# A change to a kernel

A Trainium2 kernel in raw Bass. Each change is traced through the code before it is run; then its result is given, and at the end why.

## The inputs

From the reference program:

~~~python
D_MODEL = 1024
BATCH = 1
SEQ = 256
DEPTH = 2
CTX_LEN = 256
GRID_W = 64
N_MOD = 9
D_FF = 2816
NORM_EPS = 1e-6
ATT_HEADS = 8
ATT_KV_HEADS = 2
ATT_GROUP = ATT_HEADS // ATT_KV_HEADS
ATT_HD = 128
WINDOW = 128
ATT_BLOCK = 128
ROPE_THETA = 10000.0
ML_HEADS = 4
ML_HD = 256
ML_CHUNK = 64
GDN_HEADS = 8
GDN_HD = 128
GDN_CHUNK = 64
CONV_K = 5
N_BRANCH = 3
ATT_Q_W = ATT_HEADS * ATT_HD
ATT_KV_W = ATT_KV_HEADS * ATT_HD
ML_W = ML_HEADS * ML_HD
GDN_W = GDN_HEADS * GDN_HD
IN_SPLITS = (ATT_Q_W, ATT_KV_W, ATT_KV_W, ML_W, ML_W, ML_W, ML_W, 2 * ML_HEADS, 2 * ML_HEADS,
             GDN_W, GDN_W, GDN_W, GDN_W, 2 * GDN_HEADS, 2 * GDN_HEADS, N_BRANCH * D_MODEL)
N_IN = ATT_Q_W + 2 * ATT_KV_W + 4 * ML_W + 4 * ML_HEADS + 4 * GDN_W + 4 * GDN_HEADS + N_BRANCH * D_MODEL
CTX_OUTPUT_ONLY_PARTS = (0, 3, 6, 9, 12, 15)
kernel_name = 'hybrid_gated_parallel_mixer_dit_trunk'
~~~

The reference program's inputs, by name, type and shape:

~~~text
x: float32 [1, 256, 1024]
c: float32 [1, 1024]
ctx: float32 [1, 256, 1024]
c_ctx: float32 [1024]
w_ada: float32 [2, 1024, 9216]
b_ada: float32 [2, 9216]
norm_w: float32 [2, 3, 1024]
ffn_w_gate: float32 [2, 2, 1024, 2816]
ffn_w_up: float32 [2, 2, 1024, 2816]
ffn_w_down: float32 [2, 2, 2816, 1024]
w_in: float32 [2, 1024, 12848]
attn_qk_norm: float32 [2, 2, 128]
attn_sink: float32 [2, 8]
ml_i_bias: float32 [2, 2, 4]
ml_f_bias: float32 [2, 2, 4]
ml_norm_w: float32 [2, 4, 256]
gdn_conv_w: float32 [2, 3, 5, 1024]
gdn_a_log: float32 [2, 2, 8]
gdn_dt_bias: float32 [2, 2, 8]
gdn_norm_w: float32 [2, 128]
w_branch: float32 [2, 3, 1024, 1024]
w_out: float32 [2, 1024, 1024]
~~~

## The kernel

This version passes the check below. Parts that the changes do not touch are left out, as marked.

~~~python
from contextlib import contextmanager
import numpy as np
import concourse.bass as bass
from concourse import mybir
F32 = mybir.dt.float32
F32R = mybir.dt.float32r
BF16 = mybir.dt.bfloat16
ALU = mybir.AluOpType
ACT = mybir.ActivationFunctionType
AX = mybir.AxisListType
P = 128
DEPTH, D, DFF, NMOD = 2, 1024, 2816, 9
KT = D // P
FT = DFF // P
CTX, SEQ = 256, 256
T = CTX + SEQ
# ... lines 17 to 22 left out
GH = 8
CONV_K = 5
# ... lines 25 to 35 left out
LEVELS = (1, 2, 4, 8, 16, 32, 64)
# ... lines 37 to 43 left out
    def __init__(self, sem, per, times, credit=0):
        self.sem, self.per, self.times, self.credit = sem, per, times, credit
    def n(self, run, turn, j):
        return turn * self.per + (run * self.times * self.per + j + 1 + self.credit)
class Chain:
    def __init__(self, eng, sem):
        self.eng, self.sem, self.count, self.turn = eng, sem, 0, None
# ... lines 51 to 71 left out
def weight_jobs(w_gates, w_gate, w_up, w_down, w_in, w_branch, w_out):
    jobs = {}
    for step in STEPS:
# ... lines 75 to 81 left out
        elif kind == "gates":
            jobs[step] = [Job(1, [(w_gates[l], 0, KT, P * j, 0) for j in range(2)])]
        elif kind == "gdn":
            jobs[step] = [Job(GH, [(w_in[l], 0, KT, OFF[c], P) for c in (9, 10, 11, 12)])]
        elif kind == "mlstm":
            jobs[step] = [Job(MH, [(w_in[l], 0, KT, OFF[c] + P * t, MT * P) for c in (3, 4, 5, 6) for t in range(MT)])]
        elif kind == "attn":
# ... lines 89 to 91 left out
        elif kind == "merge":
# ... lines 93 to 96 left out
        elif kind == "out":
# ... lines 98 to 101 left out
def trunk_kernel(nc, tokens, smalls, consts, levels, w_ada, w_gates, w_gate, w_up, w_down, w_in, w_branch,
# ... lines 103 to 106 left out
    def place(name, shape, dt, where=None):
        size = int(np.prod(shape[1:])) * (2 if dt == BF16 else 4)
# ... lines 109 to 114 left out
    H = place("H", [P, KT * T], F32)
# ... lines 116 to 135 left out
    sq = place("sq", [P, KT, T], F32, a)
    rms = place("rms", [P, T], F32, a)
# ... lines 138 to 161 left out
    PAD = CONV_K // 2
# ... lines 163 to 171 left out
    conv_w = place("conv_w", [P, 3 * CONV_K], F32, a)
# ... lines 173 to 179 left out
    inv = place("inv", [P, 2, NB, P], F32, a)
    inv_t = place("inv_t", [P, 2, NB, P], F32, a)
    prod = place("prod", [P, 2, NB, P], F32, a)
# ... lines 183 to 214 left out
    bank = [nc.alloc_psum_tensor(f"bank{i}", [P, 512], F32) for i in range(8)]
    def event(name, per, times, credit=0):
        return Event(nc.alloc_semaphore(name), per, times, credit)
# ... lines 218 to 235 left out
    nmul_done = event("nmul_done", KT, 1)
    nmod_done = event("nmod_done", KT, 1)
    xn_ready = event("xn_ready", KT, 1)
# ... lines 239 to 242 left out
    gate_act = event("gate_act", 6, 1)
    gate_dve = event("gate_dve", 3, 1)
    gate_pe = event("gate_pe", 2, 1)
    pad_zeroed = event("pad_zeroed", 1, 1)
    conv_filled = event("conv_filled", 3, GH, credit=1)
    conv_done = event("conv_done", 3, GH, credit=3)
    conv_silu = event("conv_silu", 3, GH)
    g_filled = event("g_filled", 1, GH)
    g_gate_done = event("g_gate_done", 1, GH)
    qk_sq = event("qk_sq", 2, GH)
    qk_ss = event("qk_ss", 2, GH)
    qk_var = event("qk_var", 2, GH)
    qk_rms = event("qk_rms", 2, GH)
    qk_ready = event("qk_ready", 2, GH)
    tok_t = event("tok_t", 2, GH)
    tok_ready = event("tok_ready", 2, GH)
    kk_done = event("kk_done", 2, GH)
    pick_ready = event("pick_ready", 2, GH)
    gam_row = event("gam_row", 2, GH)
    exp_gam = event("exp_gam", 2, GH)
    arg_ready = event("arg_ready", 2, GH)
    decay_done = event("decay_done", 2, GH)
    l_ready = event("l_ready", 2, GH)
    l_turned = event("l_turned", 2, GH)
    a_ready = event("a_ready", 2, GH)
    inv0_ready = event("inv0_ready", 2, GH)
    inv0_turned = event("inv0_turned", 2, GH)
    inv0_copied = event("inv0_copied", 2, GH)
    NL = len(LEVELS) - 1
# ... lines 272 to 279 stand in the diff
    v_new_done = event("v_new_done", 2 * NB, GH)
    v_new_ready = event("v_new_ready", 2 * NB, GH)
    ds_done = event("ds_done", 2 * (NB - 1), GH)
    state_ready = event("state_ready", 2 * (NB - 1), GH)
    o_done = event("o_done", 2, GH)
    o_first = event("o_first", 1, GH)
    o_both = event("o_both", 1, GH)
    o_sq = event("o_sq", 1, GH)
    o_ss = event("o_ss", 1, GH)
    o_var = event("o_var", 1, GH)
    o_rms = event("o_rms", 1, GH)
    head_done = event("head_done", 1, GH, credit=1)
    m_filled = event("m_filled", 8, MH, credit=8)
    m_vt = event("m_vt", MT, MH)
    m_vt_ready = event("m_vt_ready", MT, MH, credit=MT)
    m_picked = event("m_picked", 2, MH)
    m_kq = event("m_kq", 3, MH)
    m_rows = event("m_rows", 2, MH)
    m_arg = event("m_arg", 2, MH)
    m_exp = event("m_exp", 2, MH)
    m_weighted = event("m_weighted", 2, MH)
    m_num = event("m_num", 2, MH)
    m_abs = event("m_abs", 2, MH)
    m_added = event("m_added", 2, MH, credit=2)
    m_sq = event("m_sq", 1, MH)
    m_ss = event("m_ss", 1, MH)
# ... lines 306 to 359 left out
    def joined(d, sb):
        out = []
        for t0, t1, _ in sorted(reach(d, sb)):
# ... lines 363 to 381 left out
    def _(sp):
# ... lines 383 to 385 left out
        sp.dma_start(H[:, :].rearrange("p (k t) -> p k t", k=KT),
# ... lines 387 to 394 left out
        def load(u, turn_units, i, unit):
            w, row, kn, col, step = unit
# ... lines 397 to 404 left out
        for step in STEPS:
            for n, job in enumerate(jobs[step]):
                u0, m = first_unit[step, n], len(job.units)
                start = 0
                if job.turns == 1 or u0 < 4:
                    for j, unit in enumerate(job.units):
                        load(u0 + j, m, 0, unit)
                    start = 1
                if start < job.turns:
                    with sp.Fori(start, job.turns) as i:
                        for j, unit in enumerate(job.units):
                            load(u0 + j, m, i, unit)
        sp.wait_ge(stream_ready.sem, stream_ready.n(len([s for s in STEPS if s[0] == "norm"]) - 1, 0, KT - 1))
        sp.dma_start(out.rearrange("(k p) t -> p k t", p=P),
                     H[:, :].rearrange("p (k t) -> p k t", k=KT)[:, :, CTX:T]).then_inc(out_done, 16)
        sp.wait_ge(out_done, 16)
    @blk.gpsimd
    def _(pool):
        def split(u, turn_units, i, kn):
# ... lines 424 to 432 left out
            nc.gpsimd.tensor_tensor(w_lo[:, u % 2, 0:n], raw[:, u % 4, 0:n], w_hi[:, u % 2, 0:n].bitcast(F32),
                                    ALU.subtract).then_inc(split_done, 1)
        def split_job(step, n, start=0):
            job, u0 = jobs[step][n], first_unit[step, n]
            m = len(job.units)
            if job.turns == 1 or u0 < 2:
                for j, unit in enumerate(job.units):
                    split(u0 + j, m, 0, unit[2])
                start = 1
            if start < job.turns:
                with pool.Fori(start, job.turns) as i:
                    for j, unit in enumerate(job.units):
                        split(u0 + j, m, i, unit[2])
# ... lines 446 to 459 left out
        for step in STEPS:
            kind, l, p = step
            if kind == "gdn":
# ... lines 463 to 465 left out
                with pool.Fori(0, GH - 1) as h:
# ... lines 467 to 470 left out
                    level_blocks(l, h, range(1, NL))
                level_blocks(l, GH - 1, range(NL))
# ... lines 473 to 476 left out
    def _(pe):
        mm = nc.tensor.matmul
        def unit(u, i, m, kn, dst, hi, lo, start=True, stop=True, rows=None):
            rows = range(kn) if rows is None else rows
            if rows[0] == 0:
                pe.wait_ge(split_done, m * i + (u + 1))
            for k in rows:
                wh, wl = w_hi[:, u % 2, P * k:P * k + P], w_lo[:, u % 2, P * k:P * k + P]
                mm(dst, wh, hi(k), start=start and k == 0, stop=False)
                mm(dst, wh, lo(k), start=False, stop=False)
                last = mm(dst, wl, hi(k), start=False, stop=stop and k == kn - 1)
            if rows[-1] == kn - 1:
                last.then_inc(unit_done, 1)
        def xh(k):
            return xn_hi[:, k, :]
        def xl(k):
            return xn_lo[:, k, :]
        def ada():
            pe.wait_ge(dma_small, 64)
            pe.wait_ge(cond_done.sem, 1)
            for l in range(DEPTH):
                for n in range(NMOD * 2):
                    g = l * NMOD * 2 + n
                    pe.wait_ge(dma_wide[g % NWIDE], 16 * (g // NWIDE + 1))
                    for k in range(KT):
                        last = mm(bank[l][0:ADA_M, :], cond_at[:, k, ADA_M - 2 - 2 * n:2 * ADA_M - 2 - 2 * n],
                                  wide[g % NWIDE][:, k, :], start=n == 0 and k == 0,
                                  stop=n == NMOD * 2 - 1 and k == KT - 1)
                    last.then_inc(ada_done.sem, 1)
            for l in range(DEPTH):
                pe.wait_ge(ada_copied.sem, ada_copied.n(0, 0, l))
                for t in range(4):
                    last = nc.tensor.transpose(bank[2 + l][:, ADA_M * t:ADA_M * t + ADA_M],
                                               ada_rows[0:ADA_M, l, P * t:P * t + P], ident[0:ADA_M, 0:ADA_M])
                last.then_inc(ada_turned.sem, 1)
        def norm(l, j):
            r = norm_run(l, j)
            for k in range(KT):
                pe.wait_ge(sq_done.sem, sq_done.n(r, 0, k))
                last = mm(bank[7][:, :], ones, sq[:, k, :], start=k == 0, stop=k == KT - 1)
            last.then_inc(ss_done.sem, 1)
# ... lines 518 to 529 stand in the diff
            with pe.Fori(0, 2) as i:
                for j in range(4):
                    pe.wait_ge(res_done.sem, res_done.n(r, i, j - 2))
                    for c, (k0, kn) in enumerate(DOWN_CUTS):
                        unit(u0 + 3 * j + c, i, 12, kn, bank[4 + j % 2][:, :],
                             lambda k: hid_hi[:, T * (k0 + k):T * (k0 + k) + T],
                             lambda k: hid_lo[:, T * (k0 + k):T * (k0 + k) + T],
                             start=c == 0, stop=c == 2)
        def gates(step, l):
# ... lines 539 to 546 stand in the diff
            last.then_inc(gate_pe.sem, 1)
            for b in range(NB):
                last = nc.tensor.transpose(bank[3][:, P * b:P * b + P], rows_m[:, P * b:P * b + P], ident)
            last.then_inc(gate_pe.sem, 1)
        def gdn_project(l, h, j, u, i, rows=range(KT)):
            if rows[0] == 0:
                if j == 0:
                    pe.wait_ge(conv_filled.sem, conv_filled.n(l, h, -1))
                elif j == 1:
                    pe.wait_ge(g_filled.sem, g_filled.n(l, h, -1))
                else:
                    pe.wait_ge(conv_filled.sem, conv_filled.n(l, h, j - 2))
            unit(u + j, i, 4, KT, bank[j % 2][:, :], xh, xl, rows=rows)
        def gdn_squares(l, h):
            for j in range(2):
                pe.wait_ge(qk_sq.sem, qk_sq.n(l, h, j))
                mm(bank[2 + j][:, :], ones, conv[:, j, :], start=True, stop=True).then_inc(qk_ss.sem, 1)
        def gdn_head(l, h, u0, more):
            q_t, k_t, v_t = qk_n[:, 0, :], qk_n[:, 1, :], qkv[:, 2, :]
            def blocks(b):
                return slice(P * b, P * b + P)
            def project(j, k0, k1):
                if more:
                    gdn_project(l, h + 1, j, u0 + 4, h, range(k0, k1))
            pe.wait_ge(qk_ready.sem, qk_ready.n(l, h, 0))
            for b in range(NB):
                last = nc.tensor.transpose(bank[3][:, blocks(b)], k_t[:, blocks(b)], ident)
            last.then_inc(tok_t.sem, 1)
            for d in range(2):
                pe.wait_ge(pick_ready.sem, pick_ready.n(l, h, d))
                mm(bank[4 + 2 * d][:, :], pick[:, d, :], rows_m[:, :], start=True,
# ... lines 578 to 580 left out
            for b in range(NB):
                last = nc.tensor.transpose(bank[2][:, blocks(b)], v_t[:, blocks(b)], ident)
            last.then_inc(tok_t.sem, 1)
            pe.wait_ge(qk_ready.sem, qk_ready.n(l, h, 1))
            for j, x in enumerate((k_t, q_t)):
                pe.wait_ge(tok_ready.sem, tok_ready.n(l, h, j))
                for b in range(NB):
                    last = mm(bank[3 - j][:, blocks(b)], k_t[:, blocks(b)], x[:, blocks(b)], start=True, stop=True)
                last.then_inc(kk_done.sem, 1)
                if j == 0:
                    project(0, 0, 4)
            for d in range(2):
                pe.wait_ge(l_ready.sem, l_ready.n(l, h, d))
                for b in range(NB):
                    last = nc.tensor.transpose(bank[5 + 2 * d][:, blocks(b)], prod[:, d, b, :], ident)
                last.then_inc(l_turned.sem, 1)
            project(0, 4, KT)
            project(1, 0, KT)
            for d in range(2):
                pe.wait_ge(inv0_ready.sem, inv0_ready.n(l, h, d))
                for b in range(NB):
                    last = nc.tensor.transpose(bank[4 + 2 * d][:, blocks(b)], inv[:, d, b, :], ident)
                last.then_inc(inv0_turned.sem, 1)
            for v in range(NL):
                for d in range(2):
                    j = 2 * v + d
                    pe.wait_ge(block_ready.sem, block_ready.n(l, h, j))
# ... lines 608 to 640 stand in the diff
                        mm(bank[4 + 2 * d][:, 0:P], k_t[:, blocks(b)], state[:, d, :], start=True,
                           stop=True).then_inc(ks_done.sem, 1)
                if i > 0:
                    project(3, i - 1, i)
                for d in range(2):
                    b = scan_order(d)[i]
                    if i > 0:
                        mm(bank[5 + 2 * d][:, blocks(b)], state[:, d, :], q_dec[:, d, b, :], start=True, stop=False)
                    pe.wait_ge(resid_ready.sem, resid_ready.n(l, h, 2 * i + d))
                    mm(bank[4 + 2 * d][:, P:2 * P], inv_t[:, d, b, :], resid[:, d, :], start=True,
                       stop=True).then_inc(v_new_done.sem, 1)
                if i == NB - 1:
                    project(3, 3, 5)
                for d in range(2):
                    b = scan_order(d)[i]
                    pe.wait_ge(v_new_ready.sem, v_new_ready.n(l, h, 2 * i + d))
                    if i < NB - 1:
                        mm(bank[4 + 2 * d][:, 2 * P:3 * P], k_end[:, d, b, :], v_new[:, d, :], start=True,
                           stop=True).then_inc(ds_done.sem, 1)
                    last = mm(bank[5 + 2 * d][:, blocks(b)], v_new[:, d, :], p_t[:, d, b, :], start=i == 0,
                              stop=True)
                    if i == NB - 1:
                        last.then_inc(o_done.sem, 1)
            project(3, 5, KT)
            pe.wait_ge(o_sq.sem, o_sq.n(l, h, 0))
            mm(bank[2][:, :], ones, prod[:, 0, :, :].rearrange("p b t -> p (b t)"), start=True,
# ... lines 667 to 673 stand in the diff
            with pe.Fori(0, GH - 1) as h:
                gdn_head(l, h, u0, True)
            gdn_head(l, GH - 1, u0, False)
        def mlstm_project(l, h, j, u0, m=8):
            pe.wait_ge(m_filled.sem, m_filled.n(l, h, j - 2))
            unit(u0 + j, h, m, KT, bank[j % 2][:, :], xh, xl)
        def mlstm_head(l, h, u0, more):
            def project(*js):
                for j in js if more else ():
                    pe.wait_ge(m_filled.sem, m_filled.n(l, h + 1, j - 2))
                    unit(u0 + 8 + j, h, 8, KT, bank[j % 2][:, :], xh, xl)
            pe.wait_ge(m_filled.sem, m_filled.n(l, h, 5))
            pe.wait_ge(m_head.sem, m_head.n(l, h, -1))
            for v in range(MT):
                for b in range(NB):
                    last = nc.tensor.transpose(bank[5 + v][:, P * b:P * b + P],
                                               m_qkv[:, 2, v, P * b:P * b + P], ident)
                last.then_inc(m_vt.sem, 1)
            for sb in range(NB):
                dst, c0, t0 = kq_view(sb)
                for v in range(MT):
                    last = mm(dst[:, c0:c0 + T - t0], m_qkv[:, 1, v, P * sb:P * sb + P], m_qkv[:, 0, v, t0:T],
                              start=v == 0, stop=v == MT - 1)
                if sb != 2:
                    last.then_inc(m_kq.sem, 1)
            project(0)
            for d in range(2):
# ... lines 701 to 705 left out
                mm(bank[5][:, :], m_pick[:, d, :], rows_m[:, :], start=True, stop=True)
                mm(bank[6][:, :], m_pick[0:64, d, :], rows_n[0:64, :], start=True, stop=True).then_inc(m_rows.sem, 1)
                project(*((1,) if d == 0 else (3, 4)))
                pe.wait_ge(m_weighted.sem, m_weighted.n(l, h, d))
                for n in range(1 + MT):
                    dst = bank[7] if n == 0 else bank[4 + n]
                    for i, sb in enumerate(by_reach(d)):
                        w = ones if n == 0 else m_vtok[:, sb, P * (n - 1):P * n]
                        for c0, c1 in joined(d, sb):
                            last = mm(dst[:, c0:c1], w, m_w[:, sb, c0:c1], start=i == 0, stop=i == NB - 1)
# ... lines 716 to 718 left out
            for v in range(MT):
                last = mm(bank[5][:, :], ones, m_tmp[:, v, :], start=v == 0, stop=v == MT - 1)
# ... lines 721 to 729 left out
        def attn_group(l, g, u0):
            def mean_square(j):
# ... lines 732 to 734 left out
                mm(bank[3][:, :], ones, t_sq[:, j % 2, :], start=True, stop=True).then_inc(t_ss.sem, 1)
            def rotary_partner(j):
# ... lines 737 to 739 left out
                mm(bank[4][:, 0:SEQ], rot, t_raw[:, 0 if j == 0 else j + 1, CTX:T], start=True,
                   stop=True).then_inc(t_turned.sem, 1)
            for j in range(NU):
                pe.wait_ge(t_filled.sem, t_filled.n(l, g, j - 2))
                unit(u0 + j, 0, 0, KT, bank[j % 2][:, :], xh, xl)
                if j == 1:
                    mean_square(0)
                elif j == 2:
# ... lines 748 to 752 left out
                elif j > 2:
# ... lines 754 to 761 left out
            def score(n):
                b, q = divmod(n, AG)
# ... lines 764 to 766 left out
                mm(bank[5 + n % 2][:, 0:keys], t_raw[:, 2 + q, P * b:P * b + P], t_raw[:, 0, 0:keys],
                   start=True, stop=True).then_inc(t_scored.sem, 1)
            def blend(b):
# ... lines 770 to 773 left out
                for k in range(kb):
                    last = mm(bank[7][:, :], t_vtok[:, k, :], t_pt[:, b % 2, k, :], start=k == 0, stop=k == kb - 1)
# ... lines 776 to 778 left out
            for n in range(n_first(l), NQ):
                b, q = divmod(n, AG)
# ... lines 781 to 796 left out
        def merge(step, l, p):
            u0, r = first_unit[step, 0], merge_run[step]
            pe.wait_ge(*branch_whole(l, p))
            with pe.Fori(0, KT // 2) as i:
                for j in range(2):
                    pe.wait_ge(b_done.sem, b_done.n(r, i, j - 2))
                    unit(u0 + 2 * j, i, 4, KT, bank[2 * j][:, :], xh, xl)
                    unit(u0 + 2 * j + 1, i, 4, KT, bank[2 * j + 1][:, :], yh, yl)
# ... lines 805 to 809 left out
        def project_out(step, l):
            u0 = first_unit[step, 0]
            pe.wait_ge(y_split.sem, y_split.n(l, 0, KT - 1))
            with pe.Fori(0, 2) as i:
                for j in range(4):
                    pe.wait_ge(out_res.sem, out_res.n(l, i, j - 2))
                    unit(u0 + j, i, 4, KT, bank[4 + j % 2][:, :], yh, yl)
        ada()
        for step in STEPS:
# ... lines 819 to 821 left out
            elif kind == "ffn":
                ffn(step, l, p)
            elif kind == "gates":
                gates(step, l)
            elif kind == "gdn":
                gdn(step, l)
            elif kind == "mlstm":
                mlstm(step, l)
            elif kind == "attn":
                attn(step, l)
            elif kind == "merge":
                merge(step, l, p)
            elif kind == "out":
                project_out(step, l)
    @blk.scalar
    def _(act):
# ... lines 838 to 845 left out
        def norm(l, j):
            r = norm_run(l, j)
            for k in range(KT):
                if r > 0:
                    act.wait_ge(stream_ready.sem, stream_ready.n(r - 1, 0, k))
                nc.scalar.activation(sq[:, k, :], H[:, T * k:T * k + T], ACT.Square).then_inc(sq_done.sem, 1)
            log_exp_tables()
            act.wait_ge(ss_done.sem, ss_done.n(r, 0, 0))
            inv_root(rms[:, :], bank[7][:, :], 1.0 / D, (r, 0), (rvar_done, 0), rms_done)
            for k in range(KT):
                act.wait_ge(nmul_done.sem, nmul_done.n(r, 0, k))
                for c, (a0, a1) in enumerate(HALVES):
                    last = nc.scalar.activation(sq[:, k, a0:a1], sq[:, k, a0:a1], ACT.Identity,
# ... lines 859 to 868 left out
        def gates(step, l):
# ... lines 870 to 873 left out
            A(gate_a[64:P, :], bank[0][64:P, :], ACT.Sigmoid).then_inc(gate_act.sem, 1)
            A(coef[:, :], sml[:, s0 + S_ALOG:s0 + S_ALOG + 1], ACT.Exp).then_inc(gate_act.sem, 1)
            act.wait_ge(gate_dve.sem, gate_dve.n(l, 0, 0))
            A(sofp[:, :], zed[:, :], ACT.Abs).then_inc(gate_act.sem, 1)
            act.wait_ge(gate_act.sem, gate_act.n(l, 0, 2))
            A(sofp[:, :], sofp[:, :], ACT.Exp, scale=-1.0).then_inc(gate_act.sem, 1)
            act.wait_ge(gate_act.sem, gate_act.n(l, 0, 3))
            A(sofp[:, :], sofp[:, :], ACT.Ln, bias=1.0).then_inc(gate_act.sem, 1)
            act.wait_ge(gate_dve.sem, gate_dve.n(l, 0, 2))
            A(col_b[:, :, :], col_g[:, :, 64:P], ACT.Exp).then_inc(gate_act.sem, 1)
# ... lines 884 to 902 left out
                inv_root(conv[:, j, :], bank[2 + j][:, :], 1.0, (l, h), (qk_var, j), qk_rms)
        def gdn_head(l, h, u0, more):
            A = nc.scalar.activation
            def by_block(x):
                return x.rearrange("p (b t) -> p b t", b=NB)
            def fill(j):
                if more:
                    gdn_fill(l, h + 1, j, h * 4 + (u0 + 4 + j + 1))
            act.wait_ge(tok_t.sem, tok_t.n(l, h, 0))
            A(k_tok[:, :, :], by_block(bank[3][:, :]), ACT.Copy).then_inc(tok_ready.sem, 1)
            for d in range(2):
                act.wait_ge(gam_row.sem, gam_row.n(l, h, d))
                A(inv_t[:, d, :, :], by_block(bank[4 + 2 * d][:, :]), ACT.Exp).then_inc(exp_gam.sem, 1)
            act.wait_ge(tok_t.sem, tok_t.n(l, h, 1))
            A(v_tok[:, :, :], by_block(bank[2][:, :]), ACT.Copy).then_inc(tok_ready.sem, 1)
            for d in range(2):
                act.wait_ge(arg_ready.sem, arg_ready.n(l, h, d))
                A(decay[:, d, :, :], decay[:, d, :, :], ACT.Exp).then_inc(decay_done.sem, 1)
            fill(0)
            fill(1)
            for d in range(2):
                act.wait_ge(inv0_turned.sem, inv0_turned.n(l, h, d))
                A(inv_t[:, d, :, :], by_block(bank[4 + 2 * d][:, :]), ACT.Copy).then_inc(inv0_copied.sem, 1)
            for v in range(NL):
                for d in range(2):
                    act.wait_ge(prod_done.sem, prod_done.n(l, h, 2 * v + d))
# ... lines 929 to 935 stand in the diff
                    if more:
                        gdn_silu(l, h + 1, 1)
                        gdn_square(l, h + 1, 1)
                    act.wait_ge(g_filled.sem, g_filled.n(l, h, 0))
                    act.wait_ge(head_done.sem, head_done.n(l, h, -1))
                    silu(g_gate[:, :], g_raw[:, :]).then_inc(g_gate_done.sem, 1)
                if v == 4:
                    if more:
                        gdn_silu(l, h + 1, 2)
                    log_exp_tables()
            if more:
                gdn_root(l, h + 1)
            for j in range(2 * NB):
                d = j % 2
                act.wait_ge(v_new_done.sem, v_new_done.n(l, h, j))
                A(v_new[:, d, :], bank[4 + 2 * d][:, P:2 * P], ACT.Copy).then_inc(v_new_ready.sem, 1)
            act.wait_ge(o_done.sem, o_done.n(l, h, 0))
            A(o_sum, bank[5][:, :], ACT.Copy).then_inc(o_first.sem, 1)
            act.wait_ge(o_both.sem, o_both.n(l, h, 0))
            A(prod[:, 0, :, :], by_block(o_sum), ACT.Square).then_inc(o_sq.sem, 1)
            fill(3)
            act.wait_ge(o_ss.sem, o_ss.n(l, h, 0))
            inv_root(prod[:, 1, :, :], by_block(bank[2][:, :]), 1.0 / P, (l, h), (o_var, 0), o_rms)
        def gdn(step, l):
            u0 = first_unit[step, 0]
            act.wait_ge(pad_zeroed.sem, pad_zeroed.n(l, 0, 0))
# ... lines 962 to 972 left out
        def mlstm_head(l, h, u0, more):
# ... lines 974 to 981 left out
            def refill(*js):
                for j in js if more else ():
# ... lines 984 to 1017 left out
            if more:
# ... lines 1019 to 1026 left out
        def attn_group(l, g, u0):
# ... lines 1028 to 1034 left out
            for j in range(NU):
# ... lines 1036 to 1045 left out
                elif j == 2:
# ... lines 1047 to 1049 left out
                elif j > 2:
                    root(j - 2)
            root(AG)
            def exps(n):
                b, q = divmod(n, AG)
# ... lines 1055 to 1061 left out
            for n in range(n_first(l), NQ):
                b, q = divmod(n, AG)
# ... lines 1064 to 1095 left out
        for step in STEPS:
# ... lines 1097 to 1099 left out
            elif kind == "ffn":
                ffn(step, l, p)
            elif kind == "gates":
                gates(step, l)
            elif kind == "gdn":
                gdn(step, l)
            elif kind == "mlstm":
                mlstm(step, l)
            elif kind == "attn":
                attn(step, l)
            elif kind == "merge":
                merge(step, l, p)
    @blk.vector
    def _(dve):
        step_of = Chain(dve, dve_step)
        V = nc.vector
        def modulation():
            V.memset(cond_at[:, :, :].rearrange("p k c -> p (k c)"), 0.0).then_inc(cond_zeroed.sem, 1)
            dve.wait_ge(dma_small, 64)
            step_of(V.tensor_copy(lev[:, :], lev_f[:, :]))
            for l in range(DEPTH):
                dve.wait_ge(ada_done.sem, ada_done.n(0, 0, (l + 1) * NMOD * 2 - 1))
                V.tensor_copy(ada_rows[0:ADA_M, l, :], bank[l][0:ADA_M, :]).then_inc(ada_copied.sem, 1)
            for l in range(DEPTH):
                dve.wait_ge(ada_turned.sem, ada_turned.n(0, 0, l))
                b = sml[:, l * S_LAYER + S_BADA:l * S_LAYER + S_BADA + NMOD * KT].rearrange(
                    "p (n t) -> p n t", t=4)
                for c in range(2):
                    turned = bank[2 + l][:, 0:4 * ADA_M].rearrange("p (t n c) -> p n t c", t=4, c=2)[:, :, :, c]
                    step_of(V.tensor_tensor(mod[:, l, :, :].rearrange("p (n t) c -> p n t c", t=4)[:, :, :, c],
                                            turned, b, ALU.add))
                for j in range(3):
                    w = sml[:, l * S_LAYER + S_NORM + KT * j:l * S_LAYER + S_NORM + KT * (j + 1)].unsqueeze(2)
                    step_of(V.scalar_tensor_tensor(
                        out=nscale[:, l, j, :, :], in0=mod[:, l, (3 * j + 1) * KT:(3 * j + 2) * KT, :], scalar=1.0,
                        in1=w.to_broadcast([P, KT, 2]), op0=ALU.add, op1=ALU.mult))
                    step_of(V.tensor_scalar(rgate[:, l, j, :, :], mod[:, l, (3 * j + 2) * KT:(3 * j + 3) * KT, :],
                                            1.0 if j == 1 else 0.5, None, ALU.mult))
            V.memset(eps_col[:, :], EPS).then_inc(mod_done.sem, 1)
            dve.wait_ge(mod_done.sem, 1)
# ... lines 1140 to 1148 stand in the diff
                                ALU.subtract).then_inc(xn_ready.sem, 1)
        def residual(n, i, l, j, src):
            at_n = (i * 4 + n) * T
            for c, (a0, a1) in enumerate(HALVES):
                h = H[:, bass.ds(at_n + a0, a1 - a0)] if not isinstance(i, int) else H[:, at_n + a0:at_n + a1]
                last = V.scalar_tensor_tensor(out=h, in0=src[:, a0:a1], scalar=rgate[:, l, j, i * 4 + n, c:c + 1],
                                              in1=h, op0=ALU.mult, op1=ALU.add)
            return last
        def ffn(step, l, p):
            r, u0 = 2 * l + p, first_unit[step, 0]
            with step_of.turns(0, FT // 2, 4) as i:
                for j in range(2):
                    dve.wait_ge(silu_done.sem, silu_done.n(r, i, j))
                    dve.wait_ge(unit_done, i * 4 + (u0 + 2 * j + 2))
                    step_of(V.tensor_tensor(hid[:, j, :], silu_g[:, j, :], bank[2 * j + 1][:, :], ALU.mult))
                    hi = hid_hi[:, bass.ds((i * 2 + j) * T, T)]
                    lo = hid_lo[:, bass.ds((i * 2 + j) * T, T)]
                    step_of(V.tensor_copy(hi, hid[:, j, :]))
                    V.tensor_tensor(lo, hid[:, j, :], hi.bitcast(F32), ALU.subtract).then_inc(hid_ready.sem, 1)
            u0 = first_unit[step, 1]
            dve.wait_ge(hid_ready.sem, hid_ready.n(r, FT // 2 - 1, 1))
            for i in range(2):
                for n in range(4):
                    dve.wait_ge(unit_done, i * 12 + (u0 + 3 * n + 3))
                    residual(n, i, l, 2 * p, bank[4 + n % 2]).then_inc(res_done.sem, 1)
            signal_stream(l, p)
# ... lines 1175 to 1178 left out
        def gates(step, l):
# ... lines 1180 to 1182 left out
            def scan(dst, src, rows, reverse, length, reset, op0, op1, data0):
                prev = None
                for n, t0 in enumerate(range(0, T, length)):
# ... lines 1186 to 1188 left out
                    views = [x[rows, cut][:, ::-1] if reverse else x[rows, cut] for x in (dst, data0, src)]
                    step_of(V.tensor_tensor_scan(views[0], views[1], views[2], prev, op0, op1))
                    e = t0 if reverse else t0 + length - 1
                    prev = dst[rows, e:e + 1]
            step_of(V.memset(unit_row[:, :], 1.0))
            dve.wait_ge(unit_done, u0 + 2)
            V.tensor_scalar(zed[:, :], bank[1][:, :], col(S_BB), col(S_SGN), ALU.add,
                            ALU.mult).then_inc(gate_dve.sem, 1)
            dve.wait_ge(gate_act.sem, gate_act.n(l, 0, 4))
# ... lines 1198 to 1203 left out
            step_of(V.tensor_tensor(gate_a[0:64, :], gate_a[0:64, :], cum[0:64, :], ALU.subtract))
# ... lines 1205 to 1208 left out
            V.scalar_tensor_tensor(out=rows_n[0:64, :], in0=cum[0:64, :], scalar=-1.0, in1=run_max[0:64, :],
                                   op0=ALU.mult, op1=ALU.subtract).then_inc(gate_dve.sem, 1)
# ... lines 1211 to 1215 left out
            c.then_inc(gate_dve.sem, 1)
            dve.wait_ge(gate_act.sem, gate_act.n(l, 0, 5))
            step_of(V.scalar_tensor_tensor(out=col_b[:, :, :], in0=col_b[:, :, :], scalar=-1.0,
                                           in1=col_a[:, :, 64:P], op0=ALU.mult, op1=ALU.mult))
        def gdn_conv_w(l, h):
            w0 = l * S_LAYER + S_CONV
            step_of(V.tensor_copy(conv_w[:, :], sml[:, bass.ds(h * (3 * CONV_K) + w0, 3 * CONV_K)]))
        def gdn_tap(l, h, n):
            j, k = divmod(n, CONV_K)
            acc = conv[:, j, :].rearrange("p (s t) -> p s t", s=2)
            tap, src = conv_w[:, n:n + 1], padded[:, j, :, k:k + CTX]
            if k == 0:
                dve.wait_ge(conv_filled.sem, conv_filled.n(l, h, j))
                if j == 2:
                    dve.wait_ge(conv_silu.sem, conv_silu.n(l, h, -1))
                step_of(V.tensor_scalar(acc, src, tap, None, ALU.mult))
            else:
                ins = V.scalar_tensor_tensor(out=acc, in0=src, scalar=tap, in1=acc, op0=ALU.mult, op1=ALU.add)
                if k < CONV_K - 1:
                    step_of(ins)
                else:
                    ins.then_inc(conv_done.sem, 1)
# ... lines 1238 to 1252 left out
        def gdn_head(l, h, more):
            s0 = l * S_LAYER
            q_t = qk_n[:, 0, :]
            def b4(x):
                return x.rearrange("p (b t) -> p b t", b=NB)
            def spread(x):
                return x.unsqueeze(2).to_broadcast([P, NB, P])
            for d in range(2):
                dve.wait_ge(exp_gam.sem, exp_gam.n(l, h, d))
                if d == 0:
                    dve.wait_ge(head_done.sem, head_done.n(l, h, -1))
                for b in range(NB):
                    last = V.scalar_tensor_tensor(
                        out=decay[:, d, b, :], in0=bank[4 + 2 * d][:, P * b:P * b + P],
                        scalar=lane_col[:, d, 0, b:b + 1], in1=con[:, C_MIN + P * d:C_MIN + P * d + P],
                        op0=ALU.subtract, op1=ALU.min)
                last.then_inc(arg_ready.sem, 1)
            for d in range(2):
                dve.wait_ge(kk_done.sem, kk_done.n(l, h, 0))
                dve.wait_ge(decay_done.sem, decay_done.n(l, h, d))
                V.tensor_tensor(prod[:, d, :, :], b4(bank[3][:, :]), decay[:, d, :, :], ALU.mult).then_inc(
                    l_ready.sem, 1)
            for d in range(2):
                e = chunk_end(d)
                dve.wait_ge(kk_done.sem, kk_done.n(l, h, 1))
                step_of(V.tensor_tensor(p_t[:, d, :, :], b4(bank[2][:, :]), decay[:, d, :, :], ALU.mult))
                step_of(V.tensor_copy(end_col[:, d, 0, :].unsqueeze(2), decay[:, d, :, e:e + 1]))
                step_of(V.tensor_copy(end_col[:, d, 1, :].unsqueeze(2), inv_t[:, d, :, e:e + 1]))
                step_of(V.tensor_tensor(q_dec[:, d, :, :], b4(q_t), inv_t[:, d, :, :], ALU.mult))
            for d in range(2):
                dve.wait_ge(l_turned.sem, l_turned.n(l, h, d))
                V.tensor_tensor(a_mat[:, d, :, :], b4(bank[5 + 2 * d][:, :]), spread(lane_col[:, d, 1, :]),
                                ALU.mult).then_inc(a_ready.sem, 1)
                dve.wait_ge(a_ready.sem, a_ready.n(l, h, d))
                m = lev[:, d * len(LEVELS) * P:(d * len(LEVELS) + 1) * P].unsqueeze(1).to_broadcast([P, NB, P])
# ... lines 1288 to 1312 stand in the diff
                    if i == 0:
                        dve.wait_ge(lane_ready.sem, lane_ready.n(l, h, d))
                        V.tensor_copy(resid[:, d, :], v_beta[:, d, b, :]).then_inc(resid_ready.sem, 1)
                    else:
                        dve.wait_ge(ks_done.sem, ks_done.n(l, h, 2 * (i - 1) + d))
                        V.scalar_tensor_tensor(
                            out=resid[:, d, :], in0=bank[4 + 2 * d][:, 0:P], scalar=lane_col[:, d, 2, b:b + 1],
                            in1=v_beta[:, d, b, :], op0=ALU.mult, op1=ALU.add).then_inc(resid_ready.sem, 1)
                if i < NB - 1:
                    for d in range(2):
                        b = scan_order(d)[i]
                        dve.wait_ge(ds_done.sem, ds_done.n(l, h, 2 * i + d))
                        if i == 0:
                            V.tensor_copy(state[:, d, :], bank[4 + 2 * d][:, 2 * P:3 * P]).then_inc(
                                state_ready.sem, 1)
                        else:
                            V.scalar_tensor_tensor(
                                out=state[:, d, :], in0=state[:, d, :], scalar=end_col[:, d, 1, b:b + 1],
                                in1=bank[4 + 2 * d][:, 2 * P:3 * P], op0=ALU.mult,
                                op1=ALU.add).then_inc(state_ready.sem, 1)
            dve.wait_ge(o_done.sem, o_done.n(l, h, 1))
            dve.wait_ge(o_first.sem, o_first.n(l, h, 0))
            V.tensor_tensor(o_sum, o_sum, bank[7][:, :], ALU.add).then_inc(o_both.sem, 1)
            if more:
                gdn_norm(l, h + 1)
            dve.wait_ge(o_rms.sem, o_rms.n(l, h, 0))
            step_of(V.tensor_tensor(b4(o_sum), b4(o_sum), prod[:, 1, :, :], ALU.mult))
# ... lines 1340 to 1345 left out
            V.tensor_tensor(lo, o_sum, hi.bitcast(F32), ALU.subtract).then_inc(head_done.sem, 1)
        def gdn(step, l):
            V.memset(padded[:, :, :, :].rearrange("p a b c -> p (a b c)"), 0.0).then_inc(pad_zeroed.sem, 1)
            dve.wait_ge(pad_zeroed.sem, pad_zeroed.n(l, 0, 0))
            gdn_conv_w(l, 0)
            for n in range(3 * CONV_K):
                gdn_tap(l, 0, n)
# ... lines 1353 to 1356 left out
        def mlstm_head(l, h, u0):
# ... lines 1358 to 1391 left out
            for v in range(MT):
# ... lines 1393 to 1397 left out
                last = V.tensor_tensor(lo, m_h[:, v, :], hi.bitcast(F32), ALU.subtract)
# ... lines 1399 to 1402 left out
        def attn_group(l, g, u0):
# ... lines 1404 to 1416 left out
            def split_o(b):
# ... lines 1418 to 1421 left out
                V.tensor_tensor(lo, t_o[:, :, :], hi.bitcast(F32), ALU.subtract).then_inc(t_osplit.sem, 1)
            def row_max(n):
                b, q = divmod(n, AG)
# ... lines 1425 to 1440 left out
            for n in range(n_first(l), NQ):
                b, q = divmod(n, AG)
# ... lines 1443 to 1470 left out
        def project_out(step, l):
            u0 = first_unit[step, 0]
            dve.wait_ge(b_done.sem, b_done.n(max(r for s, r in merge_run.items() if s[1] == l), KT // 2 - 1, 1))
            for k in range(KT):
                cut = slice(T * k, T * k + T)
                step_of(V.tensor_copy(y_hi[:, cut], y_sum[:, cut]))
                V.tensor_tensor(y_lo[:, cut], y_sum[:, cut], y_hi[:, cut].bitcast(F32),
                                ALU.subtract).then_inc(y_split.sem, 1)
# ... lines 1479 to 1486 left out
        for step in STEPS:
# ... lines 1488 to 1490 left out
            elif kind == "ffn":
                ffn(step, l, p)
            elif kind == "gates":
                gates(step, l)
            elif kind == "gdn":
                gdn(step, l)
            elif kind == "mlstm":
                mlstm(step, l)
            elif kind == "attn":
                attn(step, l)
            elif kind == "merge":
                merge(step, l, p)
            elif kind == "out":
                project_out(step, l)
    block.__exit__(None, None, None)
def _layout(**inputs):
# ... lines 1507 to 1512 left out
    for l in range(DEPTH):
# ... lines 1514 to 1516 left out
        s[:, S_CONV:S_CONV + 3 * GH * CONV_K] = a["gdn_conv_w"][l].reshape(3, CONV_K, GH, P).transpose(
# ... lines 1518 to 1554 left out
    inv = (f(10000.0) ** (-np.arange(quarter, dtype=f) / f(quarter))).astype(f)
    tok = np.arange(SEQ)
    for i in range(P):
        pos = (tok // 64 if i < half else tok % 64).astype(f)
        ang = pos * inv[i % quarter]
# ... lines 1560 to 1587 left out
~~~

## The check

Each version is built for the chip and then run in the instruction-level simulator with its race detector on. The run must end, and the outputs must be finite and agree with the reference within bounds. A version can fail by a data race, a semaphore race, a deadlock, NaN or inf, wrong values, a read of memory that it has not written, or a refusal by the build. The simulator fills memory that was never written with NaN and refuses most reads of bytes that still belong to an earlier tile. The race detector takes semaphore waits and drains, with what follows from them, as order. Queue order serves between TensorE's matmuls and transposes, except in the row-tile case below; on another engine it does not order a compute instruction's write after an earlier compute instruction's read, whatever the distance. It also counts as data races, when nothing orders them, two engines on one PSUM bank and 32-partition quadrant, reads included; two matmuls from different row tiles of one tiling mode into one bank and quadrant; and two Pool instructions in which different Q7 cores both read or both write the same 16 partitions, the cores being counted from each operand's start partition. A wait on an engine's compute instruction covers its earlier compute instructions. Most reads of SBUF or PSUM bytes last written under another tensor's name are refused, padding included.

## Change 1, to the kernel above

~~~diff
--- before.py
+++ after.py
@@ -272,8 +272,10 @@
     block_ready = event("block_ready", 2 * NL, GH)
     prod_done = event("prod_done", 2 * NL, GH)
     prod_ready = event("prod_ready", 2 * NL, GH)
-    corr_done = event("corr_done", 2 * NL, GH)
-    inv_ready = event("inv_ready", 2 * NL, GH)
+    corr_t_done = event("corr_t_done", 2 * NL, GH)
+    corr_done = event("corr_done", 2 * (NL - 1), GH)
+    inv_t_ready = event("inv_t_ready", 2 * NL, GH)
+    inv_ready = event("inv_ready", 2 * (NL - 1), GH)
     lane_ready = event("lane_ready", 2, GH)
     ks_done = event("ks_done", 2 * (NB - 1), GH)
     resid_ready = event("resid_ready", 2 * NB, GH)
@@ -518,12 +520,15 @@
         def ffn(step, l, p):
             r = 2 * l + p
             u0, nr = first_unit[step, 0], norm_run(l, 2 * p)
-            for k in range(KT):
-                pe.wait_ge(xn_ready.sem, xn_ready.n(nr, 0, k))
             with pe.Fori(0, FT // 2) as i:
                 for j in range(2):
                     pe.wait_ge(hid_ready.sem, hid_ready.n(r, i, j - 2))
-                    unit(u0 + 2 * j, i, 4, KT, bank[2 * j][:, :], xh, xl)
+                    if j == 0:
+                        for k in range(KT):
+                            pe.wait_ge(xn_ready.sem, xn_ready.n(nr, 0, k))
+                            unit(u0, i, 4, KT, bank[0][:, :], xh, xl, rows=(k,))
+                    else:
+                        unit(u0 + 2, i, 4, KT, bank[2][:, :], xh, xl)
                     unit(u0 + 2 * j + 1, i, 4, KT, bank[2 * j + 1][:, :], xh, xl)
             u0 = first_unit[step, 1]
             pe.wait_ge(hid_ready.sem, hid_ready.n(r, FT // 2 - 1, 1))
@@ -539,8 +544,12 @@
             u0 = first_unit[step, 0]
             for k in range(KT):
                 pe.wait_ge(xn_ready.sem, xn_ready.n(norm_run(l, 1), 0, k))
-            for j in range(2):
-                unit(u0 + j, 0, 2, KT, bank[j][:, :], xh, xl)
+                unit(u0, 0, 2, KT, bank[0][:, :], xh, xl, rows=(k,))
+            unit(u0 + 1, 0, 2, KT, bank[1][:, :], xh, xl)
+            pe.wait_ge(gate_act.sem, gate_act.n(l, 0, 0))
+            gdn_project(l, 0, 0, u0 + 2, 0)
+            pe.wait_ge(gate_dve.sem, gate_dve.n(l, 0, 0))
+            gdn_project(l, 0, 1, u0 + 2, 0)
             pe.wait_ge(gate_dve.sem, gate_dve.n(l, 0, 1))
             for b in range(NB):
                 last = nc.tensor.transpose(bank[2][:, P * b:P * b + P], gate_a[:, P * b:P * b + P], ident)
@@ -608,33 +617,37 @@
                     if v == 0:
                         pe.wait_ge(inv0_copied.sem, inv0_copied.n(l, h, d))
                     else:
-                        pe.wait_ge(inv_ready.sem, inv_ready.n(l, h, j - 2))
+                        pe.wait_ge(inv_t_ready.sem, inv_t_ready.n(l, h, j - 2))
                     for b in range(NB):
                         last = mm(bank[4 + 2 * d][:, blocks(b)], decay[:, d, b, :], inv_t[:, d, b, :],
                                   start=True, stop=True)
                     last.then_inc(prod_done.sem, 1)
                 if v == 0:
                     project(2, 0, 4)
-                elif v == 4 and more:
+                elif v == NL - 1 and more:
+                    pe.wait_ge(inv_ready.sem, inv_ready.n(l, h, 2 * NL - 3))
                     gdn_squares(l, h + 1)
                 for d in range(2):
                     j = 2 * v + d
                     pe.wait_ge(prod_ready.sem, prod_ready.n(l, h, j))
+                    if v > 0:
+                        pe.wait_ge(inv_ready.sem, inv_ready.n(l, h, j - 2))
                     for b in range(NB):
                         last = mm(bank[5 + 2 * d][:, blocks(b)], inv[:, d, b, :], prod[:, d, b, :],
                                   start=True, stop=True)
+                    last.then_inc(corr_t_done.sem, 1)
                     if v < NL - 1:
                         for b in range(NB):
-                            last = mm(bank[4 + 2 * d][:, blocks(b)], prod[:, d, b, :], inv[:, d, b, :],
+                            last = mm(bank[2 + d][:, blocks(b)], prod[:, d, b, :], inv[:, d, b, :],
                                       start=True, stop=True)
-                    last.then_inc(corr_done.sem, 1)
+                        last.then_inc(corr_done.sem, 1)
                 if v == 0:
                     project(2, 4, KT)
             for i in range(NB):
                 for d in range(2):
                     b = scan_order(d)[i]
                     if i == 0 and d == 0:
-                        pe.wait_ge(inv_ready.sem, inv_ready.n(l, h, 2 * NL - 1))
+                        pe.wait_ge(inv_t_ready.sem, inv_t_ready.n(l, h, 2 * NL - 1))
                         pe.wait_ge(lane_ready.sem, lane_ready.n(l, h, 1))
                     elif i > 0:
                         pe.wait_ge(state_ready.sem, state_ready.n(l, h, 2 * (i - 1) + d))
@@ -667,7 +680,7 @@
                stop=True).then_inc(o_ss.sem, 1)
         def gdn(step, l):
             u0 = first_unit[step, 0]
-            for j in range(4):
+            for j in (2, 3):
                 gdn_project(l, 0, j, u0, 0)
             pe.wait_ge(gate_dve.sem, gate_dve.n(l, 0, 2))
             gdn_squares(l, 0)
@@ -929,7 +942,7 @@
                     A(prod[:, d, :, :], by_block(bank[4 + 2 * d][:, :]), ACT.Copy).then_inc(prod_ready.sem, 1)
                 if v == 0:
                     fill(2)
-                if v == 2 and more:
+                if v == 1 and more:
                     gdn_silu(l, h + 1, 0)
                     gdn_square(l, h + 1, 0)
                 if v == 3:
@@ -1140,9 +1153,13 @@
         def norm(l, j):
             r = norm_run(l, j)
             dve.wait_ge(rms_done.sem, rms_done.n(r, 0, 0))
-            for k in range(KT):
-                V.tensor_tensor(sq[:, k, :], H[:, T * k:T * k + T], rms[:, :], ALU.mult).then_inc(nmul_done.sem, 1)
-            for k in range(KT):
+            for k in range(KT + 2):
+                if k < KT:
+                    V.tensor_tensor(sq[:, k, :], H[:, T * k:T * k + T], rms[:, :],
+                                    ALU.mult).then_inc(nmul_done.sem, 1)
+                if k < 2:
+                    continue
+                k -= 2
                 dve.wait_ge(nmod_done.sem, nmod_done.n(r, 0, k))
                 step_of(V.tensor_copy(xn_hi[:, k, :], sq[:, k, :]))
                 V.tensor_tensor(xn_lo[:, k, :], sq[:, k, :], xn_hi[:, k, :].bitcast(F32),
@@ -1288,25 +1305,32 @@
                 step_of(V.tensor_tensor(inv[:, d, :, :], a_mat[:, d, :, :], m, ALU.mult))
                 V.tensor_tensor(inv[:, d, :, :], ident.unsqueeze(1).to_broadcast([P, NB, P]), inv[:, d, :, :],
                                 ALU.subtract).then_inc(inv0_ready.sem, 1)
+            if more:
+                gdn_conv_w(l, h + 1)
+                for n in range(CONV_K):
+                    gdn_tap(l, h + 1, n)
             for d in range(2):
                 dve.wait_ge(tok_ready.sem, tok_ready.n(l, h, 1))
                 step_of(V.tensor_tensor(k_end[:, d, :, :], k_tok[:, :, :], spread(end_col[:, d, 0, :]), ALU.mult))
                 V.tensor_tensor(v_beta[:, d, :, :], v_tok[:, :, :], spread(lane_col[:, d, 1, :]),
                                 ALU.mult).then_inc(lane_ready.sem, 1)
-            if more:
-                gdn_conv_w(l, h + 1)
-            for j in range(2 * NL):
-                v, d = divmod(j, 2)
-                dve.wait_ge(corr_done.sem, corr_done.n(l, h, j))
-                if j < 2:
-                    dve.wait_ge(inv0_copied.sem, inv0_copied.n(l, h, d))
-                if v < NL - 1:
-                    V.tensor_tensor(inv[:, d, :, :], inv[:, d, :, :], b4(bank[4 + 2 * d][:, :]), ALU.subtract)
-                V.tensor_tensor(inv_t[:, d, :, :], inv_t[:, d, :, :], b4(bank[5 + 2 * d][:, :]),
-                                ALU.subtract).then_inc(inv_ready.sem, 1)
-                for n in (2 * j, 2 * j + 1):
-                    if more and n < 3 * CONV_K:
-                        gdn_tap(l, h + 1, n)
+            n = CONV_K
+            for v in range(NL):
+                for d in range(2):
+                    j = 2 * v + d
+                    dve.wait_ge(corr_t_done.sem, corr_t_done.n(l, h, j))
+                    if v == 0:
+                        dve.wait_ge(inv0_copied.sem, inv0_copied.n(l, h, d))
+                    V.tensor_tensor(inv_t[:, d, :, :], inv_t[:, d, :, :], b4(bank[5 + 2 * d][:, :]),
+                                    ALU.subtract).then_inc(inv_t_ready.sem, 1)
+                    if v < NL - 1:
+                        dve.wait_ge(corr_done.sem, corr_done.n(l, h, j))
+                        V.tensor_tensor(inv[:, d, :, :], inv[:, d, :, :], b4(bank[2 + d][:, :]),
+                                        ALU.subtract).then_inc(inv_ready.sem, 1)
+                    for _ in range(2 if d == 1 and v in (1, 2) else 1):
+                        if more and n < 3 * CONV_K:
+                            gdn_tap(l, h + 1, n)
+                            n += 1
             for i in range(NB):
                 for d in range(2):
                     b = scan_order(d)[i]
~~~

### Trace

1. Hunks in order.
 - Events: `corr_done` and `inv_ready` shrink from 2*NL=12 to 2*(NL-1)=10 per head. `corr_t_done` and `inv_t_ready` are new, at 12.
 - PE `ffn`: the `xn_ready` waits move inside the loop, and bank 0's unit is issued row by row.
 - PE `gates`: row-wise unit `u0`, then gdn units `u0+2` and `u0+3` into banks 0 and 1.
 - PE level loop: the inv correction moves from bank 4+2d to bank 2+d. `gdn_squares` moves from v=4 to v=NL-1.
 - PE `gdn`: only projections 2 and 3 remain.
 - ACT: silu/square 0 moves from v=2 to v=1.
 - DVE `norm`: multiply and split are interleaved at a lag of 2.
 - DVE `gdn_head`: five taps move ahead of `lane_ready`; `inv_t` is updated before `inv`; the remaining taps are respaced.

2. Event counts. LEVELS has 7 entries, so NL=6. `corr_t_done` is incremented for v=0..5 and d=0,1, giving 12. `corr_done` sits under `if v < NL - 1`, giving 10. DVE increments `inv_t_ready` 12 times and `inv_ready` 10 times. The waits on `inv_ready` use j-2: at v=1 these are 0 and 1, at v=3 they are 4 and 5, at v=5 they are 8 and 9. The squares wait uses 2*NL-3=9, the last index. The scan waits for `inv_t_ready` index 11, also the last. Per-turn totals match `per`, so later heads and layer 1 stay aligned.

3. Can a partial unit miscount? `unit(..., rows=(k,))` waits for the split only at row 0, passes start only at k=0, and increments `unit_done` only at row 7. For k=0..7 that is one wait and one increment. Bank 0's accumulation group stays open across semaphore waits, but no other matmul enters bank 0 meanwhile. In `ffn` the repeated `xn_ready` waits in later turns are already satisfied. Starting at `xn_ready` 0 still covers every DVE instruction before the norm, and `sq_done`, waited earlier by PE, covers older ACT reads. The early start does not expose bank 0.

4. DVE `norm`, trips 0 to 9. Trips 0 and 1 only multiply. Trip 2 multiplies k=2 and then waits `nmod_done` 0; trip 7 multiplies 7 and splits 5; trips 8 and 9 split 6 and 7. ACT's k-th modulation waits for `nmul_done` k, already issued by then, so there is no cycle. `sq[:, k]` is overwritten after `rms_done`, which follows the PE sum. ACT signals `nmod_done` before the split reads it. Both events still increment in k order, 8 times.

5. Gates overlap: is bank 0 free when gdn unit 0 starts? PE waits `gate_act` 0, on the Sigmoid reading `bank[0][64:P, :]`; that wait covers earlier ACT instructions. Bank 1 is read by the `zed` instruction, which increments `gate_dve` 0, and PE waits for it. Printed DVE gate lines read bank 1 only for `zed`. The omitted gate lines cannot be inspected for another reader of bank 0.

6. Unit numbering and progress. The gates job has two units, so `u0+2` is the next unit, provided gdn is the next step; the STEPS list is omitted. `gdn_project` adds j, so units u0+2 and u0+3 run in gates and gdn's own u0+2 and u0+3 follow: PE consumes six units in order. `conv_filled.n(l, 0, -1)` is 1 at l=0, the credit; `g_filled` gives 0. At l=1 these are 25 and 8, met by layer 0. Where the credit is supplied is left out. ACT's and DVE's gate work up to `gate_dve` 1 needs only units u0 and u0+1, both already issued, so PE reaches its transposes. Banks 2 and 3 carry those transposes, apart from the projections.

7. Bank 2+d at v=0. Earlier contents: bank 3 is the k product read into `prod`, and bank 2 the q product read into `p_t`. Both DVE reads precede the `inv0_ready` instructions on DVE, and PE waited `inv0_ready` for both d. A wait on an engine's compute instruction covers its earlier compute instructions, so the first correction does not overwrite live data or meet a reader. ACT's copies of `k_tok` and `v_tok` were waited through `tok_ready`.

8. A middle trip, v=2, d=1, j=5. PE waits `inv_t_ready` 3 and writes bank 6; ACT had read bank 6 for `prod_ready` 3, which PE already waited. After `prod_ready` 5 and `inv_ready` 3, PE writes bank 7 (its old content was read before `inv_t_ready` 3) and then bank 3 (read before `inv_ready` 3). Could DVE's early write of `inv_t` catch a PE reader? The only reader is the prod matmul, issued before the one that increments `corr_t_done` 5. The second correction reads `prod` and `inv`. DVE writes `inv` only after `corr_done` 5, past both readers. ACT overwrites `prod[:, 1]` at v=3 only after `prod_done` 7, later in PE order than the corrections. DVE's read-after-write of its own `inv_t` is tied through PE: `inv_t_ready` 3, prod matmul, `corr_t_done` 5.

9. PSUM collisions. The Trainium skill's PSUM page counts any two engines on one bank and quadrant. While DVE reads bank 5 for j=4, PE may write bank 2; while DVE reads bank 2, PE may write 7, 3 or 4. ACT reads 4 or 6 or fills from 0 and 1. None coincide without a wait.

10. The last level: banks 2 and 3 are also the squares' target. PE waits `inv_ready` 9, whose DVE instruction reads bank 3, bank 2's read for j=8 coming before it. Only then does `gdn_squares` write. DVE reaches index 9 from v=4's `corr_done`, already issued, so no cycle forms. ACT roots follow its v loop. For the last head no squares run; PE at v=5 waited `inv_ready` 8, so `o_ss` into bank 2 is also safe.

11. Taps. Before the levels: 0–4. v=0 gives 5, 6; v=1 gives 7, then 8, 9; v=2 gives 10, then 11, 12; v=3 gives 13, 14. That is 15, in order. The `step_of` total per turn is unchanged: 12 chained taps plus `conv_w`. Tap 0 needs `conv_filled` 0 of the next head; ACT's `fill(0)` stands before its `inv0_turned` waits, and PE projects 0 needing only earlier DVE work. Tap 5 needs `fill(1)`, likewise placed. Tap 10 needs `fill(2)` at ACT v=0. These do not wait for DVE's `lane_ready`.

12. ACT's silu positions. Silu 0 at v=1 needs taps 0–4, finished before v=0's updates. Silu 1 at v=3 needs tap 9, issued after v=1. Silu 2 at v=4 needs tap 14, issued in v=3 after updates that ACT's already issued copies feed. The old q data was consumed by the norm before `qk_ready`, so earlier silu 0 overwrites nothing needed. Both squares precede the PE wait at v=5.

13. Early taps overwrite `conv[:, 0]`: its last readers belonged to the current head's norm, ordered by `qk_ready` to PE and back by `kk_done`. `conv_w` overwrite is ordered by the same path.

14. Operands: new matmuls keep SBUF inputs and fp32 PSUM outputs of one bank; each DVE subtract has one PSUM input. Pool's level waits are omitted; nothing printed there uses the changed events.

15. Weighing. No printed line produces a fault. The riskiest new access is the reuse of banks 2 and 3, closed by `pe.wait_ge(inv_ready.sem, inv_ready.n(l, h, 2 * NL - 3))` and, per level, by the j-2 wait. Residual doubt lies in the omitted credit and gate lines. The forecast is a pass.

Verdict before the run: it passes the check (chance of passing: 85 in 100).

### Result

The version passed the check.

## Why change 1 passed

A near version failed with a data race:

~~~text
PsumBankConflict: PSUM bank conflict (core 0): PE WRITE(bank3) and the earlier DVE READ(bank3) both use PSUM bank 3, partitions 0-31, and nothing orders them: the earlier instruction is DVE instruction #269 and engine PE is only synchronized with DVE instructions through #268.
Prior Instruction I-13541 : DVE TensorTensor wait:S[corr_done]>=R[DVE_tmp_13538] out=[dt.float32@inv_105_set+512:[[1024, 128], [1, 512]]] in=[dt.float32@inv_105_set+512:[[1024, 128], [1, 512]], dt.float32@bank3_set:[[512, 128], [1, 512]]] op=AluOpType.subtract  update:S[inv_ready]++1
[cut]
~~~

From that version to this one:

~~~diff
--- before.py
+++ after.py
@@ -626,4 +626,5 @@
                     project(2, 0, 4)
                 elif v == NL - 1 and more:
+                    pe.wait_ge(inv_ready.sem, inv_ready.n(l, h, 2 * NL - 3))
                     gdn_squares(l, h + 1)
                 for d in range(2):
~~~

The risk is the new home of the inv correction. It now lands in `bank[2 + d]`, and `gdn_squares(l, h + 1)` writes banks 2 and 3 at v = NL - 1 = 5. DVE's last correction reads are j = 8 from bank 2 and j = 9 from bank 3. DVE updates `inv_t` first and signals `inv_t_ready`, then reads bank 3 and signals `inv_ready`. PE's level-5 waits on `inv_t_ready` 8 and 9 therefore cover the bank 2 read of j = 8, but stop one instruction short of the bank 3 read. `pe.wait_ge(inv_ready.sem, inv_ready.n(l, h, 2 * NL - 3))` waits for index 9 and covers both.

The near version lacks only that line. Its message names DVE #269, the `inv` subtract reading bank 3 that updates `inv_ready`, with PE synchronized only through #268. That fits #268 being the `inv_t` subtract of j = 9 and the PE write being the second squares matmul. The PE line is likely, since the message does not name it; the level corrections have their own `inv_ready` waits.

The rule is in the message and in the Trainium skill's PSUM page: PE and VectorE may not touch one bank and quadrant unordered. By the check, a wait on an engine's compute instruction covers that instruction and the engine's earlier compute instructions; the message shows that it does not cover the next one.

On a chip. No chip run of this version is shown, and a pass in the simulator leaves that open.

The trace in hindsight. The forecast was right. Step 10 decided it: it tied `inv_ready` 9 to the bank 3 read, placed bank 2's j = 8 read before it, and showed that no cycle forms. Step 15 called the reuse of banks 2 and 3 the riskiest access and named the same line as what closes it. Steps 5 and 6 left the other gate lines, the STEPS order and the source of the credit open; steps 12 and 13 lean on unprinted norm lines, and step 14 on unprinted Pool lines. The pass settles these doubts for the simulator only.

To carry over. When one completion event is split in two and a result moves to another PSUM bank, check every later writer of that bank for a wait on the event that follows the bank's last read, not on the sibling event signalled one instruction earlier.
